# A change to a kernel

A Trainium2 kernel in raw Bass. Each change is traced through the code before it is run; then its result is given, and at the end why.

## The inputs

From the reference program:

~~~python
D_MODEL = 1024
BATCH = 1
SEQ = 512
DEPTH = 1
CHUNK = 64
MIX_WIDTH = D_MODEL
HG_WIDTH = MIX_WIDTH // 2
CONV_WIDTH = MIX_WIDTH - HG_WIDTH
HG_EXPAND = 128
HG_HEADS = HG_WIDTH // HG_EXPAND
HG_DK = HG_EXPAND
HG_DV = HG_WIDTH // HG_HEADS
CONV_K = 3
N_MEM = 256
XA_HEADS = 4
XA_HEAD_DIM = D_MODEL // XA_HEADS
D_FF = ((8 * D_MODEL // 3 + 255) // 256) * 256
IN_COLS = 4 * HG_WIDTH + 3 * CONV_WIDTH
EPS = 1e-6
kernel_name = "hymba_hgrn2_shortconv_macaron_block"
_drawn_inputs = setup_inputs
def setup_inputs(seed: int = 0) -> dict:
    key = jax.random.key(seed)
    ks = iter(jax.random.split(key, 32))
    def nrm(shape, scale):
        return jax.random.normal(next(ks), shape, jnp.float32) * scale
    def gain(shape):
        return 1.0 + nrm(shape, 0.02)
    L = DEPTH
    return {
        "x": nrm((BATCH, SEQ, D_MODEL), 1.0),
        "mem": nrm((BATCH, N_MEM, D_MODEL), 1.0),
        "ffn1_norm": gain((L, D_MODEL)),
        "ffn1_w_gu": nrm((L, D_MODEL, 2 * D_FF), D_MODEL ** -0.5),
        "ffn1_w_down": nrm((L, D_FF, D_MODEL), D_FF ** -0.5),
        "mix_norm": gain((L, D_MODEL)),
        "w_in": nrm((L, D_MODEL, IN_COLS), D_MODEL ** -0.5),
        "lb_logits": nrm((DEPTH + 1, HG_WIDTH), 0.5),
        "hg_norm": gain((L, HG_DV)),
        "conv_w": nrm((L, CONV_K, CONV_WIDTH), CONV_K ** -0.5),
        "conv_norm": gain((L, CONV_WIDTH)),
        "w_out": nrm((L, MIX_WIDTH, D_MODEL), MIX_WIDTH ** -0.5),
        "xa_norm": gain((L, D_MODEL)),
        "mem_norm": gain((L, D_MODEL)),
        "xa_wq": nrm((L, D_MODEL, D_MODEL), D_MODEL ** -0.5),
        "xa_wkv": nrm((L, D_MODEL, 2 * D_MODEL), D_MODEL ** -0.5),
        "xa_wo": nrm((L, D_MODEL, D_MODEL), D_MODEL ** -0.5),
        "ffn2_norm": gain((L, D_MODEL)),
        "ffn2_w_gu": nrm((L, D_MODEL, 2 * D_FF), D_MODEL ** -0.5),
        "ffn2_w_down": nrm((L, D_FF, D_MODEL), D_FF ** -0.5),
        "final_norm": gain((D_MODEL,)),
    }
def setup_inputs(seed=0):
    import zlib
    import numpy as np
    out = dict(_drawn_inputs(seed))
    spreads = {}
    factors = {'ffn1_norm': 5.079,
     'lb_logits': 3.118,
     'hg_norm': 8.0,
     'conv_norm': 4.782,
     'xa_norm': 8.0,
     'mem_norm': 8.0,
     'ffn2_norm': 8.0,
     'final_norm': 2.952}
    for name, (base, spread) in spreads.items():
        noise = np.random.default_rng([zlib.crc32(name.encode()), seed]).standard_normal(out[name].shape)
        drawn = base * np.exp(spread * noise) if base else spread * noise
        out[name] = __import__('jax').numpy.asarray(drawn.astype(out[name].dtype))
    for name, factor in factors.items():
        out[name] = (out[name] * factor).astype(out[name].dtype)
    return out
~~~

## The kernel

This version passes the check below. Parts that the changes do not touch are left out, as marked.

~~~python
import concourse.bass as bass
from concourse import mybir
from contextlib import ExitStack
D = 1024
T = 512
KC = D // 128
FF = 2816
FC = FF // 128
HEADS = 4
CC = 4
M = 256
XH = 4
CHUNK = 128
NCH = T // CHUNK
TT = T // 128
EPS = 1e-6
HALVES = [slice(0, T // 2), slice(T // 2, T)]
SLOTS = 4
UNIT = 1024
# ... lines 20 to 26 stand in the diff
U_DOWN1 = U_FFN1 + N_UP
U_MIX = U_DOWN1 + N_DOWN
MIX_SLOTS = [("f", 0), ("q", 0), ("v", 0), ("v", 1), ("v", 2), ("v", 3),
# ... lines 30 to 34 left out
XA_ORDER = [("q", 0), ("q", 1), ("vx", 0), ("S", 0), ("vx", 1), ("q", 2), ("T", 0), ("q", 3), ("O", 0),
            ("q", 4), ("S", 1), ("q", 5), ("q", 6), ("T", 1), ("S", 2), ("q", 7), ("O", 1), ("T", 2), ("S", 3), ("O", 2)]
# ... lines 37 to 52 left out
Q = T // 2
# ... lines 54 to 67 left out
def block_kernel(nc, w_all, x_t, mem_t, params, consts_mask, ident_d, out):
# ... lines 69 to 74 left out
    MULT, ADD, SUB = ALU.mult, ALU.add, ALU.subtract
    ctx = ExitStack()
    with ctx:
        def sb(name, shape, dt=f32, where=ctx):
            return where.enter_context(nc.sbuf_tensor(name, shape, dt))
        def sem(name):
            return ctx.enter_context(nc.semaphore(name))
# ... lines 82 to 87 left out
        rstd = sb("rstd", [128, T])
        acc = sb("acc", [128, T])
# ... lines 90 to 96 stand in the diff
        masks = sb("masks", [128, MASK_COLS], u8)
# ... lines 98 to 110 stand in the diff
            return ap.rearrange("p (k t) -> p k t", k=4)
        t_h = [by_k(tiles(zr, 2 * o, 2)) for o in range(4)]
# ... lines 113 to 121 left out
                return tiles(zr, j), tiles(zr, HID + j)
            return tiles(zr, NF + 2 * (j - NF)), tiles(zr, NF + 2 * (j - NF) + 1)
# ... lines 124 to 147 stand in the diff
        mh = sb("mh", [128, KC, M], f32r, kv_mem)
        ml = sb("ml", [128, KC, M], f32r, kv_mem)
# ... lines 150 to 165 left out
        score_bank = [ctx.enter_context(nc.psum_tensor(f"score{i}", [128, 512], f32)) for i in range(2)]
        o_bank = ctx.enter_context(nc.psum_tensor("o_bank", [128, 512], f32))
        n_bank = ctx.enter_context(nc.psum_tensor("n_bank", [128, 512], f32))
        E_bank = [score_bank[0][:, 0:Q], bank[3][:, 0:Q]]
        b_bank = [score_bank[1][:, 0:Q], bank[1][:, 0:Q]]
        c_bank = [o_bank[:, 0:Q], bank[2][:, 0:Q]]
        p1 = [rstd[:, 0:Q], rstd[:, Q:T]]
# ... lines 173 to 177 left out
        piece_hi = sem("piece_hi")
        piece_lo = sem("piece_lo")
# ... lines 180 to 185 stand in the diff
        x_gain = sem("x_gain")
        out_new = sem("out_new")
# ... lines 188 to 193 left out
        group_read = sem("group_read")
# ... lines 195 to 206 left out
        consts_ready = sem("consts_ready")
# ... lines 208 to 211 left out
        k_ready = sem("k_ready")
        act_out = sem("act_out")
        silu_done = sem("silu_done")
        lf_ready = sem("lf_ready")
        diff_ready = sem("diff_ready")
        exp_ready = sem("exp_ready")
        score_in = sem("score_in")
        score_done = sem("score_done")
        score_read = sem("score_read")
        kd_ready = sem("kd_ready")
        qd_ready = sem("qd_ready")
        kdT_ready = sem("kdT_ready")
        S_ready = sem("S_ready")
        o_done = sem("o_done")
# ... lines 226 to 273 left out
        DIFFS = len(LEVELS) + 1
        EXPS = DIFFS + 1
        FN = {s_: i for i, s_ in enumerate([s_ for s_ in MIX_SLOTS if s_[0] in "qfg"])}
# ... lines 277 to 281 left out
        for kind, i in MIX_SLOTS:
# ... lines 283 to 312 left out
        def x_slot(a):
            return 2 if a == 6 else a % 2
        def score_no(h, a):
            return NL * h + a
        block = ctx.enter_context(nc.Block())
        @block.sync
        def _(sp):
            sp.dma_start(par[:, :], params).then_inc(par_loaded, 16)
            for k in range(KC):
                sp.dma_start(x[:, k, :], x_t[k, :, :]).then_inc(x_loaded[k], 16)
                if k + 1 >= 2 and k + 1 < KC:
# ... lines 324 to 331 stand in the diff
                    for c in range(SLOTS):
                        sp.wait_ge(lo_ready, i * SLOTS + (c - SLOTS + 1))
                        sp.dma_start(raw[:, c, :], w_all[bass.ds(i * SLOTS + c, 1), :, :].rearrange("a p n -> p (a n)"))\
                          .then_inc(raw_loaded[c], 16)
            def pairs(u0, which):
                for j in range(ST[which]):
                    u, p = u0 + 2 * (PRE[which] + j), j % 2
                    if j < 2:
                        sp.wait_ge(lo_ready, u - 2)
                    else:
                        sp.wait_ge(sums_made, ST[0] * which + j - 1)
                        sp.wait_ge(a22_lo, ST[0] * which + j - 1)
                    sp.dma_start(raw[:, 2 * p + 1, :].rearrange("p (a n) -> p a n", a=2),
                                 w_all[u:u + 2, :, 0:T].rearrange("a p n -> p a n")).then_inc(raw_loaded[2 * p + 1], 16)
                    sp.dma_start(raw[:, 2 * p, :], w_all[u, :, :]).then_inc(raw_loaded[2 * p], 16)
                    sp.dma_start(a22[p], w_all[u + 1, :, T:2 * T]).then_inc(a22_loaded[p], 16)
                for c in range(SLOTS):
                    if c % 2 == 0:
                        sp.wait_ge(sums_made, ST[0] * which + ST[which] - 1 + c // 2)
                    sp.dma_start(raw[:, c, :], w_all[u0 + P_UNIT + c, :, :]).then_inc(raw_loaded[c], 16)
# ... lines 352 to 356 left out
            for h in range(2):
                for m in range(0, KC, 2):
                    sp.wait_ge(out_new, KC // 2 * h + m // 2 + 1)
                    sp.dma_start(out[m:m + 2, :, HALVES[h]].rearrange("a p t -> p a t"), x[:, m:m + 2, HALVES[h]])\
                      .then_inc(out_stored, 16)
            sp.wait_ge(out_stored, 16 * KC)
        @block.gpsimd
        def _(pool):
            def lo(slot):
                for k in range(0, KC, 2):
                    two = slice(128 * k, 128 * k + 256)
                    ins = nc.gpsimd.tensor_tensor(wl[:, slot, two], raw[:, slot, two], wh[:, slot, two].bitcast(f32), SUB)
                ins.then_inc(lo_ready, 1)
# ... lines 370 to 388 left out
        def _(act):
# ... lines 390 to 407 left out
            def new_x(phase, m, qn, split=True, i=None):
# ... lines 409 to 411 left out
                if split:
                    name = ["ffn1", "mix", "xa", "ffn2"][phase]
                    if i is None:
                        dst, gcol = xh[:, m, :], pcol(name, m)
                    else:
                        dst = xh[:, bass.ds(i * 4 + m, 1), :].rearrange("p a t -> p (a t)")
# ... lines 418 to 423 left out
            def link(ins):
                own[0] += 1
                ins.then_inc(act_step, 1)
                act.wait_ge(act_step, own[0])
# ... lines 428 to 588 left out
            for k in range(KC):
                ks = slice(128 * k, 128 * k + 128)
                if k > 0:
                    act.wait_ge(piece_loaded[k], 16)
                    ins = nc.scalar.activation(wh[:, :, ks], raw[:, :, ks], ACT.Copy)
                    if k < KC - 1:
                        ins.then_inc(piece_hi, 1)
                    else:
                        ins.then_inc(hi_ready, SLOTS)
                act.wait_ge(x_loaded[k], 16)
                nc.scalar.activation(xh[:, k, :], x[:, k, :], ACT.Copy, scale=pcol("ffn1", k)).then_inc(x_hi, 1)
# ... lines 600 to 602 left out
            act.wait_ge(consts_ready, 3)
            act.wait_ge(lb_diff, 1)
            nc.scalar.activation(lbs[:, 1:3, :], lbs[:, 1:3, :], ACT.Exp).then_inc(lb_exp, 1)
            ffn("ffn1", 0)
# ... lines 607 to 629 stand in the diff
                if kind == "N":
                    inverse_root(("N", h), osq[:, :], n_bank[:, :], 128)
                    act.wait_ge(cat_new, h + 1)
                    nc.scalar.activation(cat_h[:, h, :], onrm, ACT.Copy).then_inc(cat_hi, 1)
            for at, (kind, c) in enumerate(MIX_SLOTS):
                if at == 0:
                    inverse_root("mix", rstd[:, :], n_bank[:, :], D)
# ... lines 637 to 649 stand in the diff
                if at == len(MIX_SLOTS) - 2:
                    act.wait_ge(cat_lo, HEADS)
# ... lines 652 to 655 left out
            inverse_root("conv", osq[:, :], n_bank[:, :], 128 * CC)
# ... lines 657 to 678 left out
            for kind, i in XA_ORDER + [("T", 3), ("O", 3)]:
# ... lines 680 to 691 left out
                if kind == "S":
# ... lines 693 to 695 left out
                    for t in range(TT):
                        nc.scalar.activation(P[:, t, :], score_bank[t // 2][:, (t % 2) * M:(t % 2 + 1) * M], ACT.Exp,
                                             bias=smax[:, t:t + 1], scale=1.0 / 16, accum_out=ssum[:, t:t + 1])\
# ... lines 699 to 713 left out
            for h, bk in enumerate((n_bank, o_bank)):
# ... lines 715 to 717 left out
                link(nc.scalar.activation(rstd[:, HALVES[h]], bk[:, HALVES[h]], ACT.Ln, bias=eps, scale=1.0 / D))
                nc.scalar.activation(rstd[:, HALVES[h]], rstd[:, HALVES[h]], ACT.Exp, scale=-0.5).then_inc(rms_ready, 1)
        @block.vector
        def _(dve):
            steps = [0]
            def link(ins):
                steps[0] += 1
                ins.then_inc(dve_step, 1)
                dve.wait_ge(dve_step, steps[0])
# ... lines 727 to 733 stand in the diff
            V_.memset(cols[:, :], 0.0).then_inc(c21_read, 2)
# ... lines 735 to 739 left out
            link(V_.tensor_tensor(lbs[:, 0, :], l0, l1, ALU.max))
            V_.tensor_tensor(lbs[:, 1, :], l0, lbs[:, 0, :], SUB)
            V_.tensor_tensor(lbs[:, 2, :], l1, lbs[:, 0, :], SUB).then_inc(lb_diff, 1)
# ... lines 743 to 755 left out
            def add_squares(n, off=0):
# ... lines 757 to 759 left out
                V_.tensor_tensor(acc[:, :], acc[:, :], sq[:, n % 2, :], ADD).then_inc(sq_added, 1)
# ... lines 761 to 775 left out
            def ffn(norm, which):
# ... lines 777 to 804 left out
                def t_make(o):
                    if o == 0:
                        dve.wait_ge(xn_new, KC * which + KC)
                        ins = V_.tensor_tensor(t_f[0], B11, B12, SUB)
                    elif o == 1:
                        dve.wait_ge(t_new, 4 * which + 1)
                        ins = V_.scalar_tensor_tensor(out=t_f[1], in0=t_f[0], scalar=-1.0, in1=B22, op0=MULT, op1=SUB)
                    elif o == 2:
                        ins = V_.tensor_tensor(t_f[2], B22, B12, SUB)
                    else:
                        dve.wait_ge(t_new, 4 * which + 2)
                        ins = V_.scalar_tensor_tensor(out=t_f[3], in0=t_f[1], scalar=-1.0, in1=B21, op0=MULT, op1=SUB)
# ... lines 817 to 849 left out
                def hid21(j, i, n):
                    p = j % 2
                    dve.wait_ge(r4_done, n + 1)
                    ins = V_.tensor_tensor(hid_part(j, i, 0), E_bank[p], gbuf[:, p, 0:Q], MULT)
# ... lines 854 to 857 left out
                def c11(j, n, u):
# ... lines 859 to 861 left out
                    ins = V_.tensor_tensor(gbuf[:, p, 0:Q], b_bank[p], p1[p], ADD)
# ... lines 863 to 991 left out
            for k in range(KC):
# ... lines 993 to 999 left out
                ins = V_.tensor_tensor(wl[:, :, ks], raw[:, :, ks], wh[:, :, ks].bitcast(f32), SUB)
                if k < KC - 1:
                    ins.then_inc(piece_lo, 1)
                else:
                    ins.then_inc(lo_ready, SLOTS)
                dve.wait_ge(x_hi, k + 1)
                V_.scalar_tensor_tensor(out=xl[:, k, :], in0=x[:, k, :], scalar=pcol("ffn1", k),
                                        in1=xh[:, k, :].bitcast(f32), op0=MULT, op1=SUB).then_inc(x_lo, 1)
# ... lines 1008 to 1012 left out
            link(V_.tensor_tensor(lbs[:, 3, :], lbs[:, 1, :], lbs[:, 2, :], ADD))
# ... lines 1014 to 1069 stand in the diff
                if kind == "L":
                    if a == 0:
                        dve.wait_ge(k_ready, h + 1)
                        dve.wait_ge(silu_done, SN["q", h] + 1)
# ... lines 1074 to 1081 left out
                    factors(h, 2 * a)
                    factors(h, 2 * a + 1)
# ... lines 1084 to 1102 stand in the diff
                if kind == "S":
                    dve.wait_ge(n_done, N["S", h] + 1)
                    for c in range(NCH - 1):
                        u = n_bank[:, 128 * c:128 * c + 128]
                        if c == 0:
# ... lines 1108 to 1114 stand in the diff
                if kind == "N":
                    dve.wait_ge(rms_ready, R["N", h] + 1)
                    V_.tensor_tensor(onrm, o_bank[:, :], osq[:, :], MULT).then_inc(o_read, 1)
                    dve.wait_ge(o_read, h + 1)
                    dve.wait_ge(silu_done, SN["g", h] + 1)
                    V_.scalar_tensor_tensor(out=onrm, in0=onrm, scalar=pcol("hgn", 0),
                                            in1=gb[:, h % 2, :], op0=MULT, op1=MULT).then_inc(cat_new, 1)
                    dve.wait_ge(cat_hi, h + 1)
                    V_.tensor_tensor(cat_l[:, h, :], onrm, cat_h[:, h, :].bitcast(f32), SUB)\
                        .then_inc(cat_lo, 1)
            for at, (kind, c) in enumerate(MIX_SLOTS):
# ... lines 1126 to 1152 stand in the diff
                elif c == 3:
                    dve.wait_ge(unit_used, U_MIX + at + 1)
                    for t in range(TT):
                        V_.tensor_scalar(V[:, t, :], bank[(G_V + t) % 4][:, :], cols[:, t:t + 1], None, MULT)\
                            .then_inc(group_read, 1)
                for st in STEPS[at]:
# ... lines 1159 to 1173 stand in the diff
            dve.wait_ge(rms_ready, R["conv"] + 1)
            for c in range(CC + 1):
# ... lines 1176 to 1178 left out
                if c > 0:
                    dve.wait_ge(cat_hi, HEADS + c)
                    V_.tensor_tensor(cat_l[:, HEADS + c - 1, :], convO[:, c - 1, :],
                                     cat_h[:, HEADS + c - 1, :].bitcast(f32), SUB).then_inc(cat_lo, 1)
            clear()
            V_.memset(rstd[:, M:2 * M], 0.0).then_inc(msq_added, 1)
            for k in range(KC):
                dve.wait_ge(msq_ready, k + 1)
                dve.wait_ge(msq_added, k + 1)
                V_.tensor_tensor(rstd[:, M:2 * M], rstd[:, M:2 * M], msq[:, k % 2, :], ADD).then_inc(msq_added, 1)
            for m in range(KC):
# ... lines 1190 to 1192 left out
                for k in range(2 * (m - 2), 2 * (m - 1)) if 2 <= m < 6 else ():
                    V_.scalar_tensor_tensor(out=memf[:, k, :], in0=memf[:, k, :], scalar=pcol("mem", k),
                                            in1=rstd[:, 0:M], op0=MULT, op1=MULT).then_inc(mem_norm, 1)
                chunk_lo(2, m, Q_X2)
                for k in range(2 * (m - 2), 2 * (m - 1)) if 2 <= m < 6 else ():
                    dve.wait_ge(mem_hi, k + 1)
                    V_.tensor_tensor(ml[:, k, :], memf[:, k, :], mh[:, k, :].bitcast(f32), SUB).then_inc(mem_lo, 1)
# ... lines 1200 to 1204 left out
            for kind, i in XA_ORDER + [("T", 3), ("O", 3)]:
                if kind == "q":
                    g = XG["q", i]
                    dve.wait_ge(unit_used, XU["q", i] + 1)
                    V_.tensor_tensor(gbuf[:, i % 2, :], bank[g % 4][:, :], rstd[:, :], MULT).then_inc(group_read, 1)
                    dve.wait_ge(q_hi, i + 1)
                    slot = (i // 2) % 2
                    V_.tensor_tensor(qhl[:, slot, 1, i % 2, :], gbuf[:, i % 2, :], qhl[:, slot, 0, i % 2, :].bitcast(f32),
                                     SUB).then_inc(q_lo, 1)
                if kind == "vx":
                    for t in range(2):
                        cs = slice(512 * i, 512 * i + 512)
# ... lines 1217 to 1265 left out
        def _(pe):
# ... lines 1267 to 1456 left out
            pe.wait_ge(consts_ready, 1)
            for _ in range(10):
                nc.tensor.matmul(n_bank[:, 0:128], ones[:, :], ones[:, :], start=True, stop=True)
            ffn(0, "ffn1", Q_X0)
            def step(kind, h, a):
                if kind in ("L", "K", "Q"):
# ... lines 1463 to 1482 stand in the diff
                    if h == 0:
                        pe.wait_ge(ident_loaded, 16)
# ... lines 1485 to 1491 stand in the diff
                    pe.wait_ge(group_read, G_V + TT + 4)
                    n_wait(("S", h))
                    for c in range(NCH - 1):
                        last = nc.tensor.matmul(n_bank[:, 128 * c:128 * c + 128], kdT[:, c, :],
                                                V[:, c, 128 * h:128 * h + 128], start=True, stop=True)
# ... lines 1497 to 1503 stand in the diff
                        ts = slice(128 * t, 128 * t + 128)
                        nc.tensor.matmul(o_bank[:, ts], V[:, t, 128 * h:128 * h + 128], attn[:, t, :],
                                         start=(t == 0), stop=False, skip_group_check=True)
# ... lines 1507 to 1513 stand in the diff
                    pe.wait_ge(osq_ready, h + 1)
                    n_wait(("N", h))
                    nc.tensor.matmul(n_bank[:, :], ones[:, :], osq[:, :], start=True, stop=True).then_inc(n_done, 1)
            for at, (kind, c) in enumerate(MIX_SLOTS):
                u = U_MIX + at
                if kind == "v":
                    pe.wait_ge(lo_ready, u + 1)
                    for t in range(TT):
# ... lines 1522 to 1524 left out
                        for kk in range(2):
                            k = 2 * c + kk
                            ts = slice(128 * t, 128 * t + 128)
# ... lines 1528 to 1590 left out
            def xa_step(kind, i):
                if kind == "q":
                    group(XU["q", i], XG["q", i], x_phase=2 if i == 0 else None)
                if kind == "vx":
                    for k2 in range(4):
                        u = XU["vx", i] + k2
                        pe.wait_ge(lo_ready, u + 1)
                        for t in range(2):
# ... lines 1599 to 1601 left out
                            for kk in range(2):
                                k = 2 * k2 + kk
                                ts = slice(128 * t, 128 * t + 128)
# ... lines 1605 to 1607 left out
                if kind == "S":
# ... lines 1609 to 1613 left out
                    for t in range(TT):
                        ts = slice(128 * t, 128 * t + 128)
# ... lines 1616 to 1641 left out
            together(U_WO, G_WO, {0: xa_steps(("T", 2), ("S", 3)), 1: xa_steps(("O", 2)),
                                  2: xa_steps(("T", 3)), 3: xa_steps(("O", 3))}, KC)
# ... lines 1644 to 1647 left out
def _pack_weights(w):
# ... lines 1649 to 1666 left out
    first = {"q": 0, "f": 4, "g": 12, "B": 16, "C": 20, "u": 24}
    for at, (kind, c) in enumerate(MIX_SLOTS):
# ... lines 1669 to 1677 left out
    for half in range(2):
        for k2 in range(4):
            units[XU["vx", half] + k2] = k_major(
                w["xa_wkv"][0][256 * k2:256 * k2 + 256, D + 512 * half:D + 512 * half + 512])
    return units
# ... lines 1683 to 1697 stand in the diff
    params = np.ascontiguousarray(np.concatenate([
        column(w["ffn1_norm"][0]), column(w["mix_norm"][0]), column(w["xa_norm"][0]), column(w["ffn2_norm"][0]),
        column(w["final_norm"]), column(w["mem_norm"][0]), column(w["hg_norm"][0]), column(w["conv_norm"][0]),
        column(w["conv_w"][0].reshape(-1)), column(w["lb_logits"].reshape(-1))], axis=1))
    arrays = {"w_all": _pack_weights(w), "x_t": x_t, "mem_t": mem_t, "params": params,
              "masks_d": _level_masks(), "ident_d": np.eye(128, dtype=np.float32)}
    nc = bacc.Bacc("TRN2", target_bir_lowering=False, num_devices=1)
    args = [nc.dram_tensor(n, a.shape, mybir.dt.from_np(a.dtype), kind="ExternalInput").ap() for n, a in arrays.items()]
    out = nc.dram_tensor("out_t", (KC, 128, T), mybir.dt.float32, kind="ExternalOutput").ap()
# ... lines 1707 to 1710 stand in the diff
~~~

## The check

Each version is built for the chip and then run in the instruction-level simulator with its race detector on. The run must end, and the outputs must be finite and agree with the reference within bounds. A version can fail by a data race, a semaphore race, a deadlock, NaN or inf, wrong values, a read of memory that it has not written, or a refusal by the build. The simulator fills memory that was never written with NaN and refuses most reads of bytes that still belong to an earlier tile. The race detector takes semaphore waits and drains, with what follows from them, as order. Queue order serves between TensorE's matmuls and transposes, except in the row-tile case below; on another engine it does not order a compute instruction's write after an earlier compute instruction's read, whatever the distance. It also counts as data races, when nothing orders them, two engines on one PSUM bank and 32-partition quadrant, reads included; two matmuls from different row tiles of one tiling mode into one bank and quadrant; and two Pool instructions in which different Q7 cores both read or both write the same 16 partitions, the cores being counted from each operand's start partition. A wait on an engine's compute instruction covers its earlier compute instructions. Most reads of SBUF or PSUM bytes last written under another tensor's name are refused, padding included.

## Change 1, to the kernel above

~~~diff
--- before.py
+++ after.py
@@ -20,7 +20,10 @@
 DOWN_SPLIT = [8, 8, 6]
 LEVELS = [64, 32, 16, 8, 4, 2, 1]
 NL = len(LEVELS) + 1
-MASK_COLS = 64 * len(LEVELS) + 128
+MASK_COLS = 128 * NL + 256
+PAIR = 258
+XW = T + 128
+CONV = 264
 U_FFN1 = 0
 N_UP = 2 * FC
 N_DOWN = KC * len(DOWN_SPLIT)
@@ -90,7 +93,7 @@
         sq = sb("sq", [128, 2, T])
         gbuf = sb("gbuf", [128, 2, T])
         ubuf = sb("ubuf", [128, 2, T])
-        convV, lf = ubuf[:, 0, :], ubuf[:, 1, :]
+        convV, convC = ubuf[:, 0, :], ubuf[:, 1, :]
         half_tanh = gbuf[:, 0, :]
         ones = sb("ones", [128, 128])
         ident = sb("ident", [128, 128])
@@ -98,13 +101,15 @@
         par = sb("par", [128, NPAR])
         lbs = sb("lbs", [128, 8, HEADS])
         few = sb("few", [128, 2])
-        eps, one = few[:, 0:1], few[:, 1:2]
+        eps, half = few[:, 0:1], few[:, 1:2]
         cols = sb("cols", [128, TT])
         ffn_mem = ExitStack()
         zf = sb("zf", [128, TILES * T], f32, ffn_mem)
         ffn_mem.close()
         zr = sb("zr", [128, TILES * T], f32r, ffn_mem)
         ffn_mem.close()
+        def by_chunk(ap):
+            return ap.rearrange("p (g c t) -> p g c t", g=2, c=2)
         def tiles(z, first, n=1):
             return z[:, first * T:(first + n) * T]
         def by_k(ap):
@@ -124,24 +129,53 @@
         cat_h = sb("cat_h", [128, KC, T], f32r)
         cat_l = sb("cat_l", [128, KC, T], f32r)
         mix_mem = ExitStack()
-        qb = sb("qb", [128, 2, T], f32, mix_mem)
-        fb = sb("fb", [128, 2, T], f32, mix_mem)
+        qf = sb("qf", [128, 2, 2 * T], f32, mix_mem)
         gb = sb("gb", [128, 2, T], f32, mix_mem)
         V = sb("V", [128, TT, 512], f32, mix_mem)
-        b = sb("b", [128, T], f32, mix_mem)
-        restart = sb("restart", [128, T], f32, mix_mem)
-        X = sb("X", [128, 3, T], f32, mix_mem)
+        b = sb("b", [128, 2 * PAIR], f32, mix_mem)
+        lf = sb("lf", [128, 2 * PAIR], f32, mix_mem)
+        restart = sb("restart", [128, 2 * PAIR], f32, mix_mem)
+        X = sb("X", [128, 3 * XW + 256], f32, mix_mem)
         attn = sb("attn", [128, TT, 128], f32, mix_mem)
-        eb = sb("eb", [128, T], f32, mix_mem)
-        kd = sb("kd", [128, T], f32, mix_mem)
+        both = sb("both", [128, 2, TT, 128], f32, mix_mem)
+        tri = sb("tri", [128, 2, 128], f32, mix_mem)
         kdT = sb("kdT", [128, TT, 128], f32, mix_mem)
         S = sb("S", [128, NCH - 1, 128], f32, mix_mem)
         osq = sb("osq", [128, T], f32, mix_mem)
         onrm = sb("onrm", [128, T], f32, mix_mem)[:, :]
-        convC = sb("convC", [128, T], f32, mix_mem)
-        convU = sb("convU", [128, 2 + T], f32, mix_mem)
+        convU = sb("convU", [128, 2, CONV], f32, mix_mem)
         convO = sb("convO", [128, CC, T], f32, mix_mem)
         mix_mem.close()
+        def four(h):
+            return qf[:, h % 2, :].rearrange("p (g s t) -> p g s t", g=2, s=4)
+        def q_of(h):
+            return four(h)[:, :, 0:4:3, :]
+        def f_of(h):
+            return four(h)[:, :, 1:3, :]
+        def in_pairs(t_):
+            return t_[:, :].rearrange("p (g w) -> p g w", g=2)
+        kd = both[:, :, 0:TT:2, :]
+        eb = both[:, :, 1:TT:2, :]
+        kd_eb = both[:, :, 0:TT:3, :]
+        eb_kd = both[:, :, 1:3, :]
+        lf_in = in_pairs(lf)[:, :, 1:257].rearrange("p g (c t) -> p g c t", c=2)
+        b_in = b[:, :].rearrange("p (g c w) -> p g c w", g=2, c=2)[:, :, :, 0:128]
+        conv_in = convU[:, :, :].rearrange("p g (c w) -> p g c w", c=2)[:, :, :, 0:128]
+        def half_of(a, s):
+            at_, m = XW * x_slot(a) + 128 * s, LEVELS[a]
+            return X[:, at_:at_ + T].rearrange("p (i n s m) -> p i n s m", i=NCH, s=2, m=m)[:, :, :, s, :]
+        def level_of(a):
+            m, first = LEVELS[a], X[:, XW * x_slot(a):XW * x_slot(a) + 1]
+            return bass.AP(first.tensor, first.offset, [list(first.ap[0]), [128 + m, 2], [2 * m, T // (2 * m)], [1, m]])
+        def keys_of(a, g):
+            at_ = XW * x_slot(a) + 256 * g + 128
+            return X[:, at_:at_ + 128]
+        def queries_of(a, g):
+            at_, m = XW * x_slot(a) + 256 * g, LEVELS[a]
+            halves = X[:, at_:at_ + 2 * (256 + m)].rearrange("p (s w) -> p s w", s=2)[:, :, 0:128]
+            return halves.rearrange("p s (n z m) -> p n s z m", z=2, m=m)[:, :, :, 0, :]
+        def chunk_of(view, c):
+            return view[:, c // 2, c % 2, :]
         xa_mem = ExitStack()
         kv_mem = ExitStack()
         memf = sb("memf", [128, KC, M], f32, kv_mem)
@@ -180,6 +214,7 @@
         x_loaded = [sem(f"x_loaded{i}") for i in range(KC)]
         par_loaded = sem("par_loaded")
         mask_loaded = sem("mask_loaded")
+        attn_ready = sem("attn_ready")
         ident_loaded = sem("ident_loaded")
         mem_loaded = sem("mem_loaded")
         out_stored = sem("out_stored")
@@ -324,8 +359,7 @@
                     sp.dma_start(raw[:, :, 128 * k + 128:128 * k + 256],
                                  w_all[0:SLOTS, :, 128 * k + 128:128 * k + 256].rearrange("u p n -> p u n"))\
                       .then_inc(piece_loaded[k + 1], 16)
-            sp.dma_start(gbuf[:, :, :].rearrange("p a t -> p (a t)")[:, 0:MASK_COLS], consts_mask)\
-              .then_inc(mask_loaded, 16)
+            sp.dma_start(masks[:, :], consts_mask).then_inc(mask_loaded, 16)
             sp.dma_start(ident[:, :], ident_d).then_inc(ident_loaded, 16)
             def whole(first, last):
                 with sp.Fori(first // SLOTS, last // SLOTS) as i:
@@ -607,23 +641,23 @@
             def decays(h, a):
                 for l in range(2 * a, 2 * a + 2 if a < 2 else len(LEVELS)):
                     act.wait_ge(diff_ready, DIFFS * h + l + 1)
-                    nc.scalar.activation(X[:, x_slot(l), :], X[:, x_slot(l), :], ACT.Exp).then_inc(exp_ready, 1)
+                    nc.scalar.activation(level_of(l), level_of(l), ACT.Exp).then_inc(exp_ready, 1)
             def step(kind, h, a):
-                f = fb[:, h % 2, :]
+                f = f_of(h)
                 if kind == "A":
                     act.preload_act_table_set("natural_log_exp_and_others")
                     act.wait_ge(lb_ready, 1)
                     link(nc.scalar.activation(f, f, ACT.Identity, bias=lbs[:, 5, h:h + 1], scale=lbs[:, 6, h:h + 1]))
-                    nc.scalar.activation(lf, f, ACT.Ln).then_inc(lf_ready, 1)
-                    nc.scalar.activation(f, f, ACT.Identity, bias=one, scale=-1.0).then_inc(k_ready, 1)
+                    nc.scalar.activation(lf_in, f, ACT.Ln).then_inc(lf_ready, 1)
+                    nc.scalar.activation(f, f, ACT.Identity, bias=half, scale=-0.5).then_inc(k_ready, 1)
                     if h == 0:
                         decays(h, 0)
                 if kind == "L" and (h, a) != (0, 0):
                     decays(h, a)
                 if kind == "K":
                     act.wait_ge(diff_ready, DIFFS * (h + 1))
-                    nc.scalar.activation(kd[:, :], kd[:, :], ACT.Exp).then_inc(exp_ready, 1)
-                    nc.scalar.activation(eb[:, :], b[:, :], ACT.Exp).then_inc(exp_ready, 1)
+                    nc.scalar.activation(eb_kd, eb_kd, ACT.Exp).then_inc(exp_ready, 1)
+                    nc.scalar.activation(kd_eb, b_in, ACT.Exp).then_inc(exp_ready, 1)
                 if kind == "O":
                     act.wait_ge(o_done, h + 1)
                     nc.scalar.activation(osq[:, :], o_bank[:, :], ACT.Square).then_inc(osq_ready, 1)
@@ -637,13 +671,14 @@
                 if at == 1:
                     inverse_root("mixcol", cols[:, :], n_bank[:, 0:TT], D)
                 if kind in "qfg":
-                    buf = {"q": qb, "f": fb, "g": gb}[kind]
+                    buf = {"q": q_of, "f": f_of, "g": lambda h: gb[:, h % 2, :]}[kind](c)
                     act.wait_ge(group_read, SLOT_GROUP[at] + 5)
                     if kind == "f":
-                        nc.scalar.activation(buf[:, c % 2, :], buf[:, c % 2, :], ACT.Sigmoid).then_inc(act_out, 1)
+                        nc.scalar.activation(buf, buf, ACT.Sigmoid).then_inc(act_out, 1)
                         act.wait_ge(act_out, FN[kind, c] + 1)
                     else:
-                        nc.scalar.activation(half_tanh, buf[:, c % 2, :], ACT.Tanh).then_inc(act_out, 1)
+                        th = half_tanh if kind == "g" else by_chunk(half_tanh)
+                        nc.scalar.activation(th, buf, ACT.Tanh, scale=1.0 if kind == "g" else 0.5).then_inc(act_out, 1)
                 ahead(U_MIX + at)
                 for st in STEPS[at]:
                     step(*st)
@@ -727,7 +762,7 @@
                 return ins
             V_ = nc.vector
             V_.memset(ones[:, :], 1.0).then_inc(consts_ready, 1)
-            V_.memset(one, 1.0).then_inc(consts_ready, 1)
+            V_.memset(half, 0.5).then_inc(consts_ready, 1)
             V_.memset(eps, EPS).then_inc(consts_ready, 1)
             link(V_.memset(acc[:, :], 0.0))
             V_.memset(rstd[:, :], 0.0).then_inc(group_read, 4)
@@ -1014,56 +1049,56 @@
             link(V_.reciprocal(lbs[:, 4, :], lbs[:, 3, :]))
             link(V_.tensor_tensor(lbs[:, 5, :], lbs[:, 1, :], lbs[:, 4, :], MULT))
             V_.tensor_scalar(lbs[:, 6, :], lbs[:, 5, :], -1.0, 1.0, MULT, ADD).then_inc(lb_ready, 1)
-            dve.wait_ge(mask_loaded, 16)
-            link(V_.tensor_copy(masks[:, :], gbuf[:, :, :].rearrange("p a t -> p (a t)")[:, 0:MASK_COLS]))
             ffn("ffn1", 0)
             link(V_.memset(restart[:, :], 1.0))
-            V_.memset(restart[:, :].rearrange("p (c t) -> p c t", t=CHUNK)[:, :, 0:1], 0.0)
+            V_.memset(in_pairs(restart)[:, :, 0:258:129], 0.0)
+            V_.memset(in_pairs(lf)[:, :, 0:258:257], 0.0)
+            V_.memset(X[:, :], 0.0)
             V_.memset(attn[:, :, :], 0.0)
-            link(V_.memset(convU[:, 0:2], 0.0))
+            dve.wait_ge(mask_loaded, 16)
+            link(V_.memset(convU[:, 0, 128:130], 0.0))
             norm_of("mix")
-            def blocks(t_, m):
-                return t_.rearrange("p (n s m) -> p n s m", s=2, m=m)
             def differences(h, a):
                 m = LEVELS[a]
-                nb = T // (2 * m)
                 if a == 6 or a < 2:
                     if h:
                         dve.wait_ge(score_done, score_no(h - 1, 6 if a == 6 else 4 + a) + 1)
                 else:
                     dve.wait_ge(score_done, score_no(h, a - 2) + 1)
-                bb, xx = blocks(b[:, :], m), blocks(X[:, x_slot(a), :], m)
-                mid = bb[:, :, 0, m - 1:m].to_broadcast([128, nb, m])
-                V_.tensor_tensor(xx[:, :, 1, :], bb[:, :, 1, :], mid, SUB)
-                V_.tensor_tensor(xx[:, :, 0, :], mid, bb[:, :, 0, :], SUB).then_inc(diff_ready, 1)
+                bb = b[:, :].rearrange("p (i w) -> p i w", i=NCH)[:, :, 0:128].rearrange("p i (n s m) -> p i n s m", s=2, m=m)
+                mid = bb[:, :, :, 1, 0:1].to_broadcast([128, NCH, 64 // m, m])
+                V_.tensor_tensor(half_of(a, 1), bb[:, :, :, 1, :], mid, SUB)
+                V_.tensor_tensor(half_of(a, 0), mid, bb[:, :, :, 0, :], SUB).then_inc(diff_ready, 1)
             def factors(h, a):
                 m = LEVELS[a]
-                xx, qq, kk = (blocks(t_, m) for t_ in (X[:, x_slot(a), :], qb[:, h % 2, :], fb[:, h % 2, :]))
+                qk = qf[:, h % 2, :].rearrange("p (i z n s m) -> p i z n s m", i=NCH, z=2, s=2, m=m)
                 dve.wait_ge(exp_ready, EXPS * h + a + 1)
-                V_.tensor_tensor(xx[:, :, 1, :], xx[:, :, 1, :], qq[:, :, 1, :], MULT)
-                V_.tensor_tensor(xx[:, :, 0, :], xx[:, :, 0, :], kk[:, :, 0, :], MULT).then_inc(score_in, 1)
+                V_.tensor_tensor(half_of(a, 1), half_of(a, 1), qk[:, :, 1, :, 1, :], MULT)
+                V_.tensor_tensor(half_of(a, 0), half_of(a, 0), qk[:, :, 0, :, 0, :], MULT).then_inc(score_in, 1)
             def take_scores(h, a):
                 s = score_no(h, a)
                 dve.wait_ge(score_done, s + 1)
                 if s > 0:
                     dve.wait_ge(score_read, s)
-                if a == 0 and h > 0:
-                    dve.wait_ge(o_done, h)
-                mk = masks[:, 64 * a:64 * a + (64 if a < len(LEVELS) else 128)]
                 if a < len(LEVELS):
-                    m = LEVELS[a]
-                    at_ = attn[:, :, :].rearrange("p t (n s m) -> p t n s m", s=2, m=m)[:, :, :, 1, :]
-                    mk = mk.rearrange("p (a n m) -> p a n m", a=1, m=m).to_broadcast([128, TT, 64 // m, m])
-                    sc = score_bank[s % 2][:, 0:T // 2].rearrange("p (t n m) -> p t n m", t=TT, m=m)
+                    mk = masks[:, 128 * a:128 * a + 128].rearrange("p (a n) -> p a n", a=1).to_broadcast([128, 2, 128])
+                    sc = score_bank[s % 2][:, 0:256].rearrange("p (g n) -> p g n", g=2)
+                    V_.copy_predicated(tri[:, :, :], mk, sc).then_inc(score_read, 1)
                 else:
-                    at_ = attn[:, :, :]
-                    mk = mk.rearrange("p (a n) -> p a n", a=1).to_broadcast([128, TT, 128])
+                    if h > 0:
+                        dve.wait_ge(o_done, h)
+                    mk = masks[:, 128 * a:128 * a + 128].rearrange("p (a n) -> p a n", a=1).to_broadcast([128, TT, 128])
                     sc = score_bank[s % 2][:, :].rearrange("p (t s) -> p t s", t=TT)
-                V_.copy_predicated(at_, mk, sc).then_inc(score_read, 1)
+                    V_.copy_predicated(attn[:, :, :], mk, sc).then_inc(score_read, 1)
+                    dve.wait_ge(score_read, s + 1)
+                    mk = masks[:, 128 * NL:].rearrange("p (a c n) -> p a c n", a=1, c=2).to_broadcast([128, 2, 2, 128])
+                    both_ways = tri[:, :, :].rearrange("p g (c n) -> p g c n", c=1).to_broadcast([128, 2, 2, 128])
+                    V_.copy_predicated(attn[:, :, :].rearrange("p (g c) n -> p g c n", g=2), mk, both_ways)\
+                        .then_inc(attn_ready, 1)
             def step(kind, h, a):
                 if kind == "A":
                     dve.wait_ge(lf_ready, h + 1)
-                    link(V_.tensor_tensor_scan(b[:, :], restart[:, :], lf, 0.0, MULT, ADD))
+                    link(V_.tensor_tensor_scan(b[:, :], restart[:, :], lf[:, :], 0.0, MULT, ADD))
                     if h == 0:
                         differences(h, 0)
                         differences(h, 1)
@@ -1084,19 +1119,17 @@
                     if a == 2:
                         factors(h, 6)
                 if kind == "K":
-                    b3 = b[:, :].rearrange("p (c t) -> p c t", t=CHUNK)
-                    last = b3[:, :, CHUNK - 1:CHUNK].to_broadcast([128, NCH, CHUNK])
-                    V_.tensor_tensor(kd[:, :].rearrange("p (c t) -> p c t", t=CHUNK), last, b3, SUB)\
-                        .then_inc(diff_ready, 1)
+                    b3 = in_pairs(b)
+                    last = b3[:, :, 128:257:128].rearrange("p g (c t) -> p g c t", t=1).to_broadcast([128, 2, 2, 128])
+                    V_.tensor_tensor(eb_kd, last, b_in, SUB).then_inc(diff_ready, 1)
                     take_scores(h, 4)
                     take_scores(h, 5)
-                    dve.wait_ge(exp_ready, EXPS * h + DIFFS)
-                    V_.tensor_tensor(kd[:, :], kd[:, :], fb[:, h % 2, :], MULT).then_inc(kd_ready, 1)
+                    dve.wait_ge(exp_ready, EXPS * (h + 1))
+                    V_.tensor_tensor(kd, kd, f_of(h), MULT).then_inc(kd_ready, 1)
                 if kind == "Q":
                     take_scores(h, 6)
                     take_scores(h, 7)
-                    dve.wait_ge(exp_ready, EXPS * (h + 1))
-                    V_.tensor_tensor(qb[:, h % 2, :], qb[:, h % 2, :], eb[:, :], MULT).then_inc(qd_ready, 1)
+                    V_.tensor_tensor(q_of(h), q_of(h), eb, MULT).then_inc(qd_ready, 1)
                     dve.wait_ge(n_done, N["Q", h] + 1)
                     V_.tensor_copy(kdT[:, :, :], n_bank[:, :].rearrange("p (t k) -> p t k", t=TT))\
                         .then_inc(kdT_ready, 1)
@@ -1108,7 +1141,8 @@
                             ins = V_.tensor_copy(S[:, 0, :], u)
                         else:
                             ins = V_.scalar_tensor_tensor(out=S[:, c, :], in0=S[:, c - 1, :],
-                                                          scalar=eb[:, CHUNK * (c + 1) - 1:CHUNK * (c + 1)],
+                                                          scalar=chunk_of(eb, c)[:, CHUNK - 1:CHUNK] if c % 2
+                                                          else chunk_of(eb, c)[:, 0:1],
                                                           in1=u, op0=MULT, op1=ADD)
                         ins.then_inc(S_ready, 1)
                         dve.wait_ge(S_ready, (NCH - 1) * h + c + 1)
@@ -1126,27 +1160,33 @@
                 g = SLOT_GROUP[at]
                 src = bank[g % 4][:, :]
                 if kind in "qfg":
-                    dst = {"q": qb, "f": fb, "g": gb}[kind][:, c % 2, :]
+                    dst = {"q": q_of, "f": f_of, "g": lambda h: gb[:, h % 2, :]}[kind](c)
                     dve.wait_ge(unit_used, U_MIX + at + 1)
                     if kind == "q" and c >= 2:
                         dve.wait_ge(o_done, c - 1)
-                    if kind == "f":
-                        V_.tensor_tensor(dst, src, rstd[:, :], MULT).then_inc(group_read, 1)
-                    else:
+                    if kind == "g":
                         V_.scalar_tensor_tensor(out=dst, in0=src, scalar=0.5, in1=rstd[:, :], op0=MULT, op1=MULT)\
                             .then_inc(group_read, 1)
                         dve.wait_ge(act_out, FN[kind, c] + 1)
                         V_.scalar_tensor_tensor(out=dst, in0=half_tanh, scalar=1.0, in1=dst, op0=ADD, op1=MULT)\
                             .then_inc(silu_done, 1)
+                    else:
+                        V_.tensor_tensor(dst, by_chunk(src), by_chunk(rstd[:, :]), MULT).then_inc(group_read, 1)
+                    if kind == "q":
+                        dve.wait_ge(act_out, FN[kind, c] + 1)
+                        for g in range(2):
+                            last = V_.scalar_tensor_tensor(out=dst[:, g], in0=by_chunk(half_tanh)[:, g], scalar=1.0,
+                                                           in1=dst[:, g], op0=ADD, op1=MULT)
+                        last.then_inc(silu_done, 1)
                 elif kind == "B":
                     dve.wait_ge(unit_used, U_MIX + at + 1)
                     V_.tensor_tensor(convO[:, c, :], src, convV, MULT).then_inc(group_read, 1)
                 elif kind == "C":
                     dve.wait_ge(unit_used, U_MIX + at + 1)
-                    V_.tensor_tensor(convC[:, :], src, rstd[:, :], MULT).then_inc(group_read, 1)
+                    V_.tensor_tensor(convC, src, rstd[:, :], MULT).then_inc(group_read, 1)
                 elif kind == "u":
                     dve.wait_ge(unit_used, U_MIX + at + 1)
-                    V_.tensor_tensor(convU[:, 2:], src, convC[:, :], MULT).then_inc(group_read, 1)
+                    V_.tensor_tensor(conv_in, by_chunk(src), by_chunk(convC), MULT).then_inc(group_read, 1)
                 elif c == 0:
                     dve.wait_ge(rms_ready, R["mixcol"] + 1)
                     clear()
@@ -1159,15 +1199,20 @@
                     step(*st)
                 if kind == "C":
                     dve.wait_ge(group_read, g + 5)
-                    link(V_.tensor_tensor(convC[:, :], convC[:, :], rstd[:, :], MULT))
+                    link(V_.tensor_tensor(convC, convC, rstd[:, :], MULT))
                 if kind == "u":
                     dve.wait_ge(group_read, g + 5)
                     w = [pcol("convw", CC * k + c) for k in range(3)]
-                    link(V_.tensor_scalar(convV, convU[:, 2:], w[2], None, MULT))
-                    link(V_.scalar_tensor_tensor(out=convV, in0=convU[:, 1:1 + T], scalar=w[1],
-                                                 in1=convV, op0=MULT, op1=ADD))
-                    link(V_.scalar_tensor_tensor(out=convV, in0=convU[:, 0:T], scalar=w[0],
-                                                 in1=convV, op0=MULT, op1=ADD))
+                    V_.tensor_copy(convU[:, :, 130:131], convU[:, :, 1:2])
+                    V_.tensor_copy(convU[:, :, 131:132], convU[:, :, 0:1])
+                    V_.tensor_copy(convU[:, 1, 128:129], convU[:, 0, 259:260])
+                    V_.tensor_copy(convU[:, 1, 129:130], convU[:, 0, 258:259])
+                    link(V_.tensor_scalar(by_chunk(convV), conv_in, w[2], None, MULT))
+                    for k in (1, 2):
+                        for c_, at_ in enumerate((k, 132 - k)):
+                            ins = V_.scalar_tensor_tensor(out=by_chunk(convV)[:, :, c_], in0=convU[:, :, at_:at_ + 128],
+                                                          scalar=w[2 - k], in1=by_chunk(convV)[:, :, c_], op0=MULT, op1=ADD)
+                        link(ins)
                     link(V_.tensor_tensor(convV, convV, rstd[:, :], MULT))
                 if kind == "B":
                     add_squares(Q_CONV + c)
@@ -1463,20 +1508,19 @@
                     first = {"L": 2 * a - 2, "K": 4, "Q": 6}[kind]
                     for l in range(first, min(first + 2, NL)) if first >= 0 else ():
                         s = score_no(h, l)
+                        sc = score_bank[s % 2]
                         if l < len(LEVELS):
                             pe.wait_ge(score_in, len(LEVELS) * h + l + 1)
-                            lhs = X[:, x_slot(l), :]
-                            rhs = lhs.rearrange("p (t n s m) -> p t n s m", t=TT, s=2, m=LEVELS[l])[:, :, :, 1, :]
-                            width = 64
-                        else:
-                            lhs = fb[:, h % 2, :]
-                            rhs = qb[:, h % 2, :].rearrange("p (t s) -> p t s", t=TT)
-                            width = 128
                         if s >= 2:
                             pe.wait_ge(score_read, s - 1)
-                        for t in range(TT):
-                            last = nc.tensor.matmul(score_bank[s % 2][:, width * t:width * (t + 1)],
-                                                    lhs[:, 128 * t:128 * t + 128], rhs[:, t], start=True, stop=True)
+                        if l < len(LEVELS):
+                            for g in range(2):
+                                last = nc.tensor.matmul(sc[:, 128 * g:128 * g + 128], keys_of(l, g), queries_of(l, g),
+                                                        start=True, stop=True)
+                        else:
+                            for t in range(TT):
+                                last = nc.tensor.matmul(sc[:, 128 * t:128 * t + 128], chunk_of(f_of(h), t),
+                                                        chunk_of(q_of(h), t), start=True, stop=True)
                         last.then_inc(score_done, 1)
                 if kind == "Q":
                     pe.wait_ge(kd_ready, h + 1)
@@ -1485,7 +1529,7 @@
                     n_wait(("Q", h))
                     for t in range(TT):
                         ts = slice(128 * t, 128 * t + 128)
-                        last = nc.tensor.transpose(n_bank[:, ts], kd[:, ts], ident[:, :])
+                        last = nc.tensor.transpose(n_bank[:, ts], chunk_of(kd, t), ident[:, :])
                     last.then_inc(n_done, 1)
                 if kind == "S":
                     pe.wait_ge(kdT_ready, h + 1)
@@ -1497,7 +1541,7 @@
                     last.then_inc(n_done, 1)
                 if kind == "O":
                     pe.wait_ge(S_ready, (NCH - 1) * (h + 1))
-                    pe.wait_ge(score_read, NL * (h + 1))
+                    pe.wait_ge(attn_ready, h + 1)
                     if h > 0:
                         pe.wait_ge(o_read, h)
                     for t in range(TT):
@@ -1507,7 +1551,7 @@
                     pe.wait_ge(qd_ready, h + 1)
                     for c in range(1, NCH):
                         cs = slice(CHUNK * c, CHUNK * c + CHUNK)
-                        last = nc.tensor.matmul(o_bank[:, cs], S[:, c - 1, :], qb[:, h % 2, cs],
+                        last = nc.tensor.matmul(o_bank[:, cs], S[:, c - 1, :], chunk_of(q_of(h), c),
                                                 start=False, stop=(c == NCH - 1), skip_group_check=True)
                     last.then_inc(o_done, 1)
                 if kind == "N":
@@ -1683,15 +1727,19 @@
 def _level_masks():
     import numpy as np
     s, t = np.arange(128)[:, None], np.arange(128)[None, :]
-    masks = [(s // (2 * m) == t // (2 * m)) & (s % (2 * m) < m) & (t % (2 * m) >= m) for m in LEVELS]
-    masks = [mask[:, np.arange(128) % (2 * m) >= m] for mask, m in zip(masks, LEVELS)]
-    return np.concatenate(masks + [s == t], 1).astype(np.float32)
+    masks = [(s // (2 * m) == t // (2 * m)) & (s // m != t // m) for m in LEVELS]
+    return np.concatenate(masks + [s == t, s > t, s < t], 1).astype(np.uint8)
+def _mirrored():
+    import numpy as np
+    t = np.arange(T).reshape(NCH, CHUNK)
+    t[0::2] = t[0::2, ::-1]
+    return t.reshape(T)
 def kernel(**inputs):
     import numpy as np
     import concourse.bacc as bacc
     from concourse.bass_utils import run_bass_kernel_spmd
     w = {n: np.asarray(a) for n, a in inputs.items()}
-    x_t = np.ascontiguousarray(w["x"][0].T).reshape(KC, 128, T)
+    x_t = np.ascontiguousarray(w["x"][0].T[:, _mirrored()]).reshape(KC, 128, T)
     mem_t = np.ascontiguousarray(w["mem"][0].T.reshape(KC, 128, M).transpose(1, 0, 2))
     def column(v):
         return v.reshape(-1, 128).T
@@ -1707,4 +1755,4 @@
     block_kernel(nc, *args, out)
     r = run_bass_kernel_spmd(nc, [arrays], core_ids=[0])
     got = r.results[0]["out_t"]
-    return np.ascontiguousarray(got.reshape(D, T).T)[None]
+    return np.ascontiguousarray(got.reshape(D, T)[:, _mirrored()].T)[None]
~~~

### Trace

1. Hunks in order.
- Constants: `MASK_COLS` = 128·8+256 = 1280, `PAIR` 258, `XW` 640, `CONV` 264.
- `lf` leaves `ubuf[:,1]` and `convC` moves there. `one` becomes `half`.
- New layouts: `qf`, `b`, `lf`, `restart`, `X`, `both`, `tri`, `convU`, with view helpers.
- New semaphore `attn_ready`. The mask DMA goes straight into `masks`.
- ACT: exps over `level_of`, `eb_kd`, `kd_eb`; k halved; tanh scale 0.5 for q.
- DVE: memsets, `differences`, `factors`, `take_scores`, K/Q/S steps, q drain, convolution.
- PE: pairwise score matmuls, `chunk_of` operands, O waits `attn_ready`.
- Host: u8 masks, even chunks mirrored on input and output.

2. Is the scan right? `restart` is zero at 0 and 129 of each 258, and `lf` is zero at 0 and 257. Chunk 0 (mirrored) gets b[j] = sum of positions 0..j-1, b[128] = total. Chunk 1 starts at 129 with an inclusive prefix, b[256] = total. `b_in` uses width 129 (0..127, 129..256), and `last` picks 128 and 256: both totals.

3. K step. `both` slots are s=0 kd0, 1 eb0, 2 kd1, 3 eb1. `eb_kd` (s 1,2) = total-b: for the mirrored chunk the inclusive prefix in time, hence eb; for the normal chunk the remainder, hence kd. `kd_eb` (s 0,3) = exp(b): kd0 and eb1. These agree with `kd` 0:4:2 and `eb` 1:4:2. State decay takes column 127 for c=1 and column 0 for c=2, where a mirrored chunk holds its last time.

4. X geometry. `half_of(a,1)` is shifted by 128. Region 1 holds half 0 of chunk 1 and half 1 of chunk 0, both keys, and `keys_of(a,0)` reads it. Queries of chunk 0 are region 0 half 0; queries of chunk 1 are region 2 half 1, reached by step 256+m. The column order n, s, m gives index 2mn+ms+m', the position itself. For g=1, regions 3, 2 and 4 serve. The largest slice ends at 1280+256+514 = 2050, below 2176. `level_of` steps 128+m, 2m, 1, exactly the written halves.

5. Do `factors` pair correctly? `qf` per pair is q0 f0 f1 q1; with (i z), z=1 is f for chunk 0 and q for chunk 1, as half 1 needs; z=0 is q0 and f1. Midpoint b[m] cancels in both directions and all exponents are at most 0. The level mask, same 2m block and different half, covers both triangles. Over seven levels every off-diagonal cell of `tri` is filled.

6. Final merge: mask columns 1024..1279 hold s>t for even chunks and s<t for odd ones. The mirrored chunk needs key position > query position, which s>t gives. The diagonal comes from level 7.

7. Is `tri` read before it is written? No memset names it. Its diagonal is true in no level mask, yet `copy_predicated(attn..., mk, both_ways)` sweeps it. The final masks never select the diagonal, so no result depends on it. The level copies name all of `tri` as their output, though predicated lanes keep old bytes. Whether a predicated write counts as written, or a deselected input element is refused, is not settled by the printed lines; the Trainium skill does not say. This stays the largest risk.

8. Can `tri` be overwritten for h+1 while the final copy of h still reads it? The earlier version waited `o_done` h at level 0 of h+1, so in the same step order S(h) precedes it. S(h) waits for `n_done` of S, whose matmul waited `kdT_ready`; that increment sits on a DVE instruction after the `tri` read. This chain orders it.

9. `attn`: its diagonal write waits `o_done` h for h>0; the `tri` merge waits `score_read` s+1; O waits `attn_ready` h+1, incremented once a head. PE reuse of score banks still waits `score_read` s-1.

10. Exps: DVE now waits `EXPS*(h+1)` in K, before the kd product, and both exps count there. The later q product and the next scan stand behind that wait. q is overwritten only after `take_scores(h,7)` has seen the diagonal matmul done.

11. Scaling: q becomes q(1+tanh(q/2)) = 2·silu(q), and k becomes 0.5-0.5f. Every product of q and k, state path included, keeps its value. g stays as it was.

12. The loop `for g in range(2)` in the q branch overwrites `g`. The later printed uses, `g + 5`, belong to kinds C and u, where that loop does not run, so no count changes.

13. Convolution: `conv_in` places chunks at 0..127 and 132..259. Columns 131 and 130 receive positions 0 and 1 of the mirrored chunk (times 127 and 126). For g=1, columns 128 and 129 receive 259 and 258 of g=0; for g=0 they are zero. Taps read k..k+127 and 132-k. The `link` after the four copies covers them, and each k ends with `link`. Columns 260..263 belong to no access pattern.

14. Operands: `tensor_tensor` uses three free dimensions, which the Trainium skill's DVE scalar-operand page supports with its three 3-D patterns. The split `scalar_tensor_tensor` calls have two. The matmul's moving operand has three free dimensions and 128 columns. VectorE takes one PSUM input each time.

15. `masks` is DMAed as u8 and its first read follows `wait_ge(mask_loaded, 16)`. Mix memory grows by 2096+2560+1024+56-2048 = 3688 bytes and masks by 704; the total cannot be formed. Hidden uses of `one` cannot be seen.

16. Host: `_mirrored` is its own inverse. V rows, `cols` and keys share the mirrored order, and the cross-attention keys and values come from unmirrored `mem`.

17. Weighing: geometry, scaling and the traced waits hold. The riskiest new access is the unwritten `tri` diagonal; the masks s>t and s<t keep it out of the values, but not certainly out of the memory check. A pass is expected narrowly, with a refused read as the main alternative.

Verdict before the run: it passes the check (chance of passing: 57 in 100).

### Result

The version read memory that it had not written, or went out of bounds.

~~~text
RuntimeError: Attempt to read data for sbuf tensor tri (id: 37) accessed memory that's potentially conflicting with
  - zr (line 82, 
~~~

## Trying a fix

Step 7 found it: the refused read is of `tri` (id 37), on bytes still belonging to `zr`, whose line 82 is the `return` in `sb`; the message then breaks off. `tri` needs initial values before its first predicated copy, as `attn` gets; one memset beside that one supplies them.

~~~diff
--- before.py
+++ after.py
@@ -1056,4 +1056,5 @@
             V_.memset(X[:, :], 0.0)
             V_.memset(attn[:, :, :], 0.0)
+            V_.memset(tri[:, :, :], 0.0)
             dve.wait_ge(mask_loaded, 16)
             link(V_.memset(convU[:, 0, 128:130], 0.0))
~~~

The memset gives every byte of `tri`, the diagonal included, to `tri`, whether the refusal came from the merge's source or from a predicated copy's kept lanes. The linked `convU` memset after it orders it before the level copies, and no count or space changes. Clearing ffn memory there is no newer risk than clearing `attn`. A race or a convolution or value fault hidden by the early stop remains possible, but the traced geometry makes passing likely. Chance of passing: 80 in 100.

The patched version passed the check.

The run confirms that ownership of `tri` was what stopped the check, and no second fault showed; the patched version was not run on a chip. It does not show which predicated copy was refused. The memset only quiets the check: the masks already kept the stale diagonal out of every result. It gives up nothing of the change and adds one instruction. The code shows no other tensor to mend.

## Why change 1 failed

The deciding rule is the check's: most reads of bytes last written under another tensor's name are refused, whether or not a mask later discards them. Before the change the level copies wrote straight into `attn`, which `V_.memset(attn[:, :, :], 0.0)` had filled, so no uncleared scratch tensor stood between. By the code only the checker objects; a chip was not run.

The trace in hindsight. Step 7 reached the exact place but left it unsettled, and step 17 forecast a narrow pass although it named a refused read as the main alternative. Neither step set the check's own sentence about bytes last written under another tensor's name, "padding included", against the allocation `tri = sb("tri", [128, 2, 128], f32, mix_mem)`, which follows `ffn_mem.close()`.

The neighbouring lines were a further sign: `attn`, the other destination of predicated copies, is cleared, and `tri` is not. Keeping unselected values out of the result closes the arithmetic question only, not the ownership one. The recounted geometry of step 4, the waits of steps 8 to 10 and the 3688 bytes of step 15 hold.

To carry over. When a change adds a scratch tensor over reused memory and its writes may leave bytes out, as predicated copies do, check that every byte an instruction reads was last written under that tensor's name, even where the masks discard the value.
